# A change to a kernel

A Trainium2 kernel in Tile. Each change is traced through the code before it is run; then its result is given, and at the end why.

## The inputs

From the reference program:

~~~python
D_MODEL = 2048
BATCH = 1
SEQ = 2048
DEPTH = 1
D_MIX = D_MODEL
W_POOL = D_MIX // 2
W_LRU = D_MIX - W_POOL
POOL_WINDOWS = (2, 4, 8, 16)
N_POOL_GROUPS = len(POOL_WINDOWS)
POOL_GROUP = W_POOL // N_POOL_GROUPS
N_LRU_HEADS = 4
LRU_HEAD = W_LRU // N_LRU_HEADS
N_DIR = 2
CONV_WIDTH = 4
LRU_C = 8.0
EPS = 1e-6
kernel_name = "bidir_hybrid_pool_rglru_block"
_first_inputs = setup_inputs
_narrow_inputs = setup_inputs
~~~

The reference program's inputs, by name, type and shape:

~~~text
x: float32 [1, 2048, 2048]
c: float32 [1, 2048]
norm_g: float32 [1, 2048]
w_ada: float32 [1, 2048, 6144]
b_ada: float32 [1, 6144]
w_in: float32 [1, 2048, 4096]
b_in: float32 [1, 4096]
w_pool: float32 [1, 4, 256, 256]
b_pool: float32 [1, 4, 256]
pool_scale: float32 [1, 1024]
conv_w: float32 [1, 4, 1024]
conv_b: float32 [1, 1024]
w_gate: float32 [1, 2, 4, 256, 512]
b_gate: float32 [1, 2, 4, 512]
lru_lambda: float32 [1, 2, 1024]
out_norm_pool_g: float32 [1, 1024]
out_norm_lru_g: float32 [1, 1024]
w_out: float32 [1, 2048, 2048]
b_out: float32 [1, 2048]
final_norm_g: float32 [2048]
~~~

## The kernel

This version passes the check below.

~~~python
from collections import defaultdict
from contextlib import ExitStack
import concourse.bass as bass
import concourse.tile as tile
from concourse import mybir
from concourse._compat import with_exitstack
F32 = mybir.dt.float32
F32R = mybir.dt.float32r
AF = mybir.ActivationFunctionType
ALU = mybir.AluOpType
D = 2048
S = 2048
EPS = 1e-6
TB = 512
PAD = 8
WINDOWS = (2, 4, 8, 16)
GROUPS = [("L", 0), ("P", 3), ("L", 1), ("L", 2), ("P", 2), ("L", 3), ("P", 1), ("P", 0)]
PAIRS = [1, 4, 6, 7, 0, 2, 3, 5]
_sizes = [("norm_g", 16), ("b_ada", 48), ("b_in", 32), ("b_pool", 8), ("pool_scale", 8), ("conv_w", 32),
          ("conv_b", 8), ("b_gate", 32), ("lam", 16), ("gn_pool", 8), ("gn_lru", 8)]
VO = {}
_o = 0
for _n, _m in _sizes:
    VO[_n] = _o
    _o += _m
NV = _o
EO = {}
_o = 128
for _w in WINDOWS:
    EO[_w] = _o
    _o += _w - 1
NC = _o
@with_exitstack
def layer(ctx: ExitStack, tc: tile.TileContext, xc, xn, c, wada, win, wgate, wpool, wout, vecs, consts, bout, fng, out):
    nc = tc.nc
    pool = lambda name, bufs, **kw: ctx.enter_context(tc.tile_pool(name=name, bufs=bufs, **kw))
    one = pool("one", 1)
    s_p = pool("s", 8)
    m_p = pool("m", 3)
    raw_p = pool("raw", 7)
    big_p = pool("big", 8)
    tmp_p = pool("tmp", 10)
    gw_p = pool("gw", 1)
    uch_p = pool("uch", 1)
    dram = pool("dram", 1, space=bass.MemoryType.DRAM)
    ps_m = pool("ps_m", 5, space=bass.MemoryType.PSUM)
    ps_x = pool("ps_x", 3, space=bass.MemoryType.PSUM)
    def raw(name):
        return raw_p.tile([128, 2, TB], F32, tag="raw", name=name)
    def tmp(name):
        return tmp_p.tile([128, TB + 16], F32, tag="tmp", name=name)
    def big(name):
        return big_p.tile([128, S + 2 * PAD], F32, tag="big", name=name)
    def pm():
        return ps_m.tile([128, TB], F32, tag="pm", name="pm")
    def px():
        return ps_x.tile([128, TB], F32, tag="px", name="px")
    load = nc.sync.dma_start
    store = nc.sync.dma_start
    act = nc.scalar.activation
    vtt = nc.vector.tensor_tensor
    stt = nc.vector.scalar_tensor_tensor
    ptt = nc.gpsimd.tensor_tensor
    vec = one.tile([128, NV], F32, name="vec")
    cst = one.tile([128, NC], F32, name="cst")
    ones = one.tile([128, 128], F32, name="ones")
    epsc = one.tile([128, 1], F32, name="epsc")
    mod = one.tile([128, 48], F32, name="mod")
    sc = one.tile([128, 16], F32, name="sc")
    shv = one.tile([128, 16], F32, name="shv")
    gcol = one.tile([128, 16], F32, name="gcol")
    bias = one.tile([128, 8, 4], F32, name="bias")
    sp8 = one.tile([128, 16], F32, name="sp8")
    sp4 = one.tile([128, 16], F32, name="sp4")
    pbias = one.tile([128, 8], F32, name="pbias")
    carry = one.tile([128, 2, 2], F32, name="carry")
    ssq = one.tile([128, 16, 4], F32, name="ssq")
    rst = one.tile([128, 16], F32, name="rst")
    def V(name, i, n=1):
        return vec[:, VO[name] + i:VO[name] + i + n]
    gscr = [[dram.tile([128, 2, TB], F32, name=f"gs{g}_{t}") for t in range(4)] for g in range(8)]
    hscr = [[dram.tile([128, 2, TB], F32, name=f"hs{g}_{t}") for t in range(4)] for g in range(4)]
    yscr = [[dram.tile([128, 2, TB], F32, name=f"ys{g}_{t}") for t in range(4)] for g in range(8)]
    rscr = [dram.tile([128, TB], F32, name=f"rs{t}") for t in range(4)]
    bg = defaultdict(list)
    def at(t, fn, *a):
        bg[t].append((fn, a))
    NT1 = 256
    NT = 384
    def where1(t):
        g, i = divmod(t, 32)
        if g == 0 and i < 16:
            return 0, i % 2, i // 2
        return g, i // 8, i % 8
    def where2(t):
        i = t - NT1
        return i // 32, i // 8 % 4, i % 8
    S_t = {}
    M_t = {}
    xraw = {}
    wraw = {}
    yraw = {}
    xacc = {}
    def m_load(t):
        if t >= NT:
            return
        r = raw("xr")
        if t < NT1:
            g, tb, p = where1(t)
            load(out=r, in_=xc[tb, p])
        else:
            tb, dc, p = where2(t)
            load(out=r, in_=wout[p, dc])
        xraw[t] = r
    def m_split(t):
        if t >= NT:
            return
        r = xraw.pop(t)
        m = m_p.tile([128, 2, 2, TB], F32R, tag="m", name="m")
        mf = m.bitcast(F32)
        act(out=m[:, 0], in_=r, func=AF.Copy)
        vtt(out=m[:, 1], in0=r, in1=mf[:, 0], op=ALU.subtract)
        M_t[t] = m
        if t < 32:
            g, tb, p = where1(t)
            if tb % 2 == 0 and p == 0:
                xacc["t"] = big("xacc")
            a = xacc["t"][:, tb % 2 * 1024:tb % 2 * 1024 + 1024].rearrange("p (j t) -> p j t", j=2)
            if p == 0:
                act(out=a, in_=r, func=AF.Square)
            else:
                act(out=r, in_=r, func=AF.Square)
                ptt(out=a, in0=a, in1=r, op=ALU.add)
            if p == 7:
                ptt(out=a[:, 0], in0=a[:, 0], in1=a[:, 1], op=ALU.add)
                xacc[tb] = a[:, 0]
    def w_load(g, p):
        r = raw("wr")
        load(out=r, in_=win[g, p])
        wraw[g, p] = r
    cacc = {}
    def c_acc(g, p, r):
        if p == 0:
            cacc[g] = tmp("cacc")
        a = cacc[g][:, :TB]
        for j in range(2):
            k = 2 * p + j
            if k == 0:
                nc.vector.tensor_scalar(out=a, in0=r[:, j], scalar1=shv[:, 0:1], scalar2=None, op0=ALU.mult)
            else:
                stt(out=a, in0=r[:, j], scalar=shv[:, k:k + 1], in1=a, op0=ALU.mult, op1=ALU.add)
    def c_fin(g):
        a = cacc.pop(g)
        ps = px()
        for n in range(4):
            nc.tensor.matmul(out=ps[:, n:n + 1], lhsT=a[:, n * 128:(n + 1) * 128], rhs=ones[:, 0:1], start=True, stop=True)
        vtt(out=bias[:, g], in0=ps[:, 0:4], in1=V("b_in", 4 * g, 4), op=ALU.add)
    def w_split(g, p, with_c):
        r = wraw.pop((g, p))
        s = s_p.tile([128, 2, 2, TB], F32R, tag="s", name="s")
        sf = s.bitcast(F32)
        for j in range(2):
            k = 2 * p + j
            act(out=s[:, 0, j], in_=r[:, j], func=AF.Copy, scale=sc[:, k:k + 1])
            stt(out=s[:, 1, j], in0=r[:, j], scalar=sc[:, k:k + 1], in1=sf[:, 0, j], op0=ALU.mult, op1=ALU.subtract)
        if with_c:
            c_acc(g, p, r)
        S_t[g, p] = s
    def y_load(tb, p):
        r = raw("yr")
        load(out=r, in_=yscr[PAIRS[p]][tb])
        yraw[tb, p] = r
    def y_split(tb, p):
        r = yraw.pop((tb, p))
        s = s_p.tile([128, 2, 2, TB], F32R, tag="s", name="s")
        sf = s.bitcast(F32)
        rn = sq[GROUPS[PAIRS[p]][0]][:, tb * TB:(tb + 1) * TB]
        for j in range(2):
            vtt(out=r[:, j], in0=r[:, j], in1=rn, op=ALU.mult)
        act(out=s[:, 0], in_=r, func=AF.Copy)
        vtt(out=s[:, 1], in0=r, in1=sf[:, 0], op=ALU.subtract)
        S_t[8 + tb, p] = s
    def mm3(ps, a, asl, b, j, first, last, jb=None):
        nc.tensor.matmul(out=ps, lhsT=a[:, 0, j, asl], rhs=b[:, 0, j], start=first, stop=False)
        nc.tensor.matmul(out=ps, lhsT=a[:, 0, j, asl], rhs=b[:, 1, j], start=False, stop=False)
        nc.tensor.matmul(out=ps, lhsT=a[:, 1, j, asl], rhs=b[:, 0, j], start=False, stop=last)
    ada_t = {}
    cact = {}
    def make_cact():
        t = big("cact")[:, :D]
        load(out=t, in_=c.broadcast_to([128, D]))
        cact["t"] = t
    def cact_silu():
        act(out=cact["t"], in_=cact["t"], func=AF.Silu)
    def ada_load(i):
        t = big("ada")[:, :D]
        load(out=t, in_=wada[i])
        ada_t[i] = t
    def ada_dot(i):
        t = ada_t.pop(i)
        nc.vector.tensor_tensor_reduce(out=t, in0=t, in1=cact["t"], op0=ALU.mult, op1=ALU.add, scale=1.0, scalar=0.0,
                                       accum_out=mod[:, i:i + 1])
    def scale_fin(p):
        sl = slice(2 * p, 2 * p + 2)
        v = sc[:, sl]
        vtt(out=v, in0=mod[:, 16 + 2 * p:18 + 2 * p], in1=V("b_ada", 16 + 2 * p, 2), op=ALU.add)
        stt(out=v, in0=v, scalar=1.0, in1=V("norm_g", 2 * p, 2), op0=ALU.add, op1=ALU.mult)
    def shift_fin(i):
        vtt(out=shv[:, i:i + 1], in0=mod[:, i:i + 1], in1=V("b_ada", i), op=ALU.add)
    def rms_chain(src, n, dst):
        ps = px()
        nc.tensor.matmul(out=ps, lhsT=ones, rhs=src, start=True, stop=True)
        act(out=dst, in_=ps, func=AF.Sqrt, scale=1.0 / n, bias=epsc)
        nc.vector.reciprocal(out=dst, in_=dst)
    R_t = {}
    def x_rms(tb):
        r = tmp("rx")
        rms_chain(xacc.pop(tb), D, r[:, :TB])
        store(out=rscr[tb], in_=r[:, :TB])
        R_t[tb] = r
    def r_load(tb):
        r = tmp("rl")
        load(out=r[:, :TB], in_=rscr[tb])
        R_t[tb] = r
    u_t = {}
    g_t = {}
    sq = {}
    def u_alloc(g):
        u_t[g] = []
        for i in range(2):
            u = big(f"u{i}")
            nc.gpsimd.memset(u[:, 0:PAD], 0.0)
            nc.gpsimd.memset(u[:, PAD + S:], 0.0)
            u_t[g].append(u)
    def usl(tb):
        return slice(PAD + tb * TB, PAD + (tb + 1) * TB)
    def evac_raw(g, tb, banks):
        if g not in u_t:
            u_alloc(g)
        gr = raw("gr")
        for n, ps in enumerate(banks):
            dst = u_t[g][n][:, usl(tb)] if n < 2 else gr[:, n - 2]
            if n % 2 == 0:
                act(out=dst, in_=ps, func=AF.Copy)
            else:
                nc.vector.tensor_copy(dst, ps)
        g_t[g, tb] = gr
    def evac_fix(g, tb):
        r = R_t.pop(tb)[:, :TB]
        gr = g_t.pop((g, tb))
        for n in range(4):
            dst = u_t[g][n][:, usl(tb)] if n < 2 else gr[:, n - 2]
            ptt(out=dst, in0=dst, in1=r, op=ALU.mult)
        store(out=gscr[g][tb], in_=gr)
    def evac(g, tb, banks):
        if g not in u_t:
            u_alloc(g)
        r = R_t.pop(tb)[:, :TB]
        gr = raw("gr")
        for n, ps in enumerate(banks):
            dst = u_t[g][n][:, usl(tb)] if n < 2 else gr[:, n - 2]
            vtt(out=dst, in0=ps, in1=r, op=ALU.mult)
        store(out=gscr[g][tb], in_=gr)
    def add_bias(g, tb):
        for i in range(2):
            v = u_t[g][i][:, usl(tb)]
            act(out=v, in_=v, func=AF.Identity, bias=bias[:, g, i:i + 1])
    gw = {}
    gwr = {}
    def gw_load(h, d):
        gwr["r"] = raw("gwr")
        load(out=gwr["r"], in_=wgate[h, d])
    def gw_split():
        r = gwr.pop("r")
        w = gw_p.tile([128, 2, 2, TB], F32R, tag="gw", name="gw")
        act(out=w[:, 0], in_=r, func=AF.Copy)
        vtt(out=w[:, 1], in0=r, in1=w.bitcast(F32)[:, 0], op=ALU.subtract)
        gw["t"] = w
    def sq_alloc(kind):
        t = big("sq" + kind)[:, :S]
        nc.gpsimd.memset(t, 0.0)
        sq[kind] = t
    def lru_unit(g, h, d, tb, b, last):
        U = u_t[g]
        us = slice(PAD - 2 + tb * TB, PAD - 2 + (tb + 1) * TB)
        st = {}
        def conv():
            for i in range(2):
                q = 2 * h + i
                a = tmp("cv")[:, :TB]
                for k in range(4):
                    src = U[i][:, PAD - 2 + k + tb * TB:PAD - 2 + k + (tb + 1) * TB]
                    cw = V("conv_w", 8 * k + q)
                    if k == 0:
                        nc.vector.tensor_scalar(out=a, in0=src, scalar1=cw, scalar2=V("conv_b", q), op0=ALU.mult, op1=ALU.add)
                    else:
                        stt(out=a if k < 3 else U[i][:, us], in0=src, scalar=cw, in1=a, op0=ALU.mult, op1=ALU.add)
        def split():
            st["x"] = x = uch_p.tile([128, 2, 2, TB], F32R, tag="uch", name="uch")
            for i in range(2):
                act(out=x[:, 0, i], in_=U[i][:, us], func=AF.Copy)
                vtt(out=x[:, 1, i], in0=U[i][:, us], in1=x.bitcast(F32)[:, 0, i], op=ALU.subtract)
        def gates(i):
            for w in range(2):
                ps = px()
                m = 2 * w + i
                for j in range(2):
                    mm3(ps, gw["t"], slice(m * 128, (m + 1) * 128), st["x"], j, j == 0, j == 1)
                st["ps", w, i] = ps
        def sig(i):
            for w in range(2):
                v = tmp("ri"[w] + "g")[:, :TB]
                act(out=v, in_=st.pop(("ps", w, i)), func=AF.Sigmoid, bias=V("b_gate", (d * 4 + h) * 4 + 2 * w + i))
                st["ri"[w], i] = v
            ptt(out=st["i", i], in0=st["i", i], in1=U[i][:, us], op=ALU.mult)
        def expo():
            for i in range(2):
                q = d * 8 + 2 * h + i
                t = tmp("th")[:, :TB]
                act(out=t, in_=st["r", i], func=AF.Tanh, scale=sp4[:, q:q + 1])
                st["t", i] = t
            for i in range(2):
                q = d * 8 + 2 * h + i
                act(out=st["r", i], in_=st["r", i], func=AF.Exp, scale=sp8[:, q:q + 1])
        def scan():
            for i in range(2):
                act(out=st["t", i], in_=st["t", i], func=AF.Sqrt)
            if d == 0:
                st["h"] = raw("hf")
            for i in range(2):
                a, t, bx = st["r", i], st["t", i], st["i", i]
                stt(out=t, in0=a, scalar=1.0, in1=t, op0=ALU.add, op1=ALU.mult)
                vtt(out=bx, in0=bx, in1=t, op=ALU.mult)
                first = tb == (0 if d == 0 else 3)
                init = 0.0 if first else carry[:, d, i:i + 1]
                if d == 0:
                    o = st["h"][:, i]
                    nc.vector.tensor_tensor_scan(out=o, data0=a, data1=bx, initial=init, op0=ALU.mult, op1=ALU.add)
                    end = o[:, TB - 1:TB]
                else:
                    o = t
                    nc.vector.tensor_tensor_scan(out=o[:, ::-1], data0=a[:, ::-1], data1=bx[:, ::-1], initial=init,
                                                 op0=ALU.mult, op1=ALU.add)
                    end = o[:, 0:1]
                if tb != (3 if d == 0 else 0):
                    nc.vector.tensor_copy(carry[:, d, i:i + 1], end)
            if d == 0:
                store(out=hscr[h][tb], in_=st["h"])
        def reload():
            st["hf"] = raw("hl")
            load(out=st["hf"], in_=hscr[h][tb])
            st["g"] = raw("gl")
            load(out=st["g"], in_=gscr[g][tb])
        def merge():
            hf, gr = st["hf"], st["g"]
            for i in range(2):
                ptt(out=hf[:, i], in0=hf[:, i], in1=st["t", i], op=ALU.add)
                act(out=gr[:, i], in_=gr[:, i], func=AF.Silu, bias=bias[:, g, 2 + i:3 + i])
            for i in range(2):
                stt(out=gr[:, i], in0=hf[:, i], scalar=V("gn_lru", 2 * h + i), in1=gr[:, i], op0=ALU.mult, op1=ALU.mult)
                act(out=hf[:, i], in_=hf[:, i], func=AF.Square)
                v = sq["L"][:, tb * TB:(tb + 1) * TB]
                ptt(out=v, in0=v, in1=hf[:, i], op=ALU.add)
            store(out=yscr[g][tb], in_=gr)
            if last:
                del u_t[g]
        if d == 0:
            at(b, conv)
        at(b, split)
        at(b + 1, gates, 0)
        at(b + 2, sig, 0)
        at(b + 2, gates, 1)
        at(b + 3, sig, 1)
        at(b + 3, expo)
        at(b + 4, scan)
        if d == 1:
            at(b + 3, reload)
            at(b + 5, merge)
    def pool_unit(g, q, tb, b, last):
        w = WINDOWS[q]
        lo = w // 2
        hi = w - lo - 1
        st = {}
        def sums():
            if tb == 0:
                r = raw("pwr")
                load(out=r[:, :, :256], in_=wpool[q])
                pw = raw_p.tile([128, 2, 2, 256], F32R, tag="raw", name="pw")
                act(out=pw[:, 0], in_=r[:, :, :256], func=AF.Copy)
                vtt(out=pw[:, 1], in0=r[:, :, :256], in1=pw.bitcast(F32)[:, 0], op=ALU.subtract)
                gw["p"] = pw
            U = u_t[g]
            st["x"] = x = uch_p.tile([128, 2, 2, TB], F32R, tag="uch", name="uch")
            for i in range(2):
                t = tmp("pt")
                n = TB + w - 2
                o = PAD + tb * TB - lo
                eng = vtt
                eng(out=t[:, :n], in0=U[i][:, o:o + n], in1=U[i][:, o + 1:o + 1 + n], op=ALU.add)
                k = 2
                while k < w:
                    n -= k
                    eng(out=t[:, :n], in0=t[:, :n], in1=t[:, k:k + n], op=ALU.add)
                    k *= 2
                t = t[:, :TB]
                if tb == 0:
                    vtt(out=t[:, :lo], in0=t[:, :lo], in1=cst[:, EO[w]:EO[w] + lo], op=ALU.mult)
                if tb == 3 and hi:
                    vtt(out=t[:, TB - hi:], in0=t[:, TB - hi:], in1=cst[:, EO[w] + lo:EO[w] + lo + hi], op=ALU.mult)
                stt(out=t, in0=t, scalar=1.0 / w, in1=U[i][:, usl(tb)], op0=ALU.mult, op1=ALU.subtract)
                act(out=x[:, 0, i], in_=t, func=AF.Copy)
                vtt(out=x[:, 1, i], in0=t, in1=x.bitcast(F32)[:, 0, i], op=ALU.subtract)
            if last:
                del u_t[g]
        def mix():
            for m in range(2):
                ps = px()
                for j in range(2):
                    mm3(ps, gw["p"], slice(m * 128, (m + 1) * 128), st["x"], j, j == 0, j == 1)
                st["ps", m] = ps
            st["g"] = raw("gl")
            load(out=st["g"], in_=gscr[g][tb])
        def fin():
            gr = st["g"]
            for m in range(2):
                c_ = 2 * q + m
                y = tmp("py")[:, :TB]
                act(out=y, in_=st.pop(("ps", m)), func=AF.Identity, scale=V("pool_scale", c_), bias=pbias[:, c_:c_ + 1])
                st["y", m] = y
            for m in range(2):
                act(out=gr[:, m], in_=gr[:, m], func=AF.Silu, bias=bias[:, g, 2 + m:3 + m])
            for m in range(2):
                y = st["y", m]
                stt(out=gr[:, m], in0=y, scalar=V("gn_pool", 2 * q + m), in1=gr[:, m], op0=ALU.mult, op1=ALU.mult)
                act(out=y, in_=y, func=AF.Square)
                v = sq["P"][:, tb * TB:(tb + 1) * TB]
                ptt(out=v, in0=v, in1=y, op=ALU.add)
            store(out=yscr[g][tb], in_=gr)
        at(b, sums)
        at(b + 1, mix)
        at(b + 2, fin)
    def softplus():
        t = tmp("sp")
        lam = V("lam", 0, 16)
        e, s, s2, q = (t[:, 16 * i:16 * i + 16] for i in range(4))
        act(out=e, in_=lam, func=AF.Abs)
        act(out=e, in_=e, func=AF.Exp, scale=-1.0)
        nc.vector.tensor_scalar(out=s, in0=e, scalar1=2.0, scalar2=None, op0=ALU.add)
        nc.vector.reciprocal(out=s, in_=s)
        vtt(out=s, in0=s, in1=e, op=ALU.mult)
        vtt(out=s2, in0=s, in1=s, op=ALU.mult)
        nc.vector.tensor_scalar(out=q, in0=s2, scalar1=2.0 / 17, scalar2=2.0 / 15, op0=ALU.mult, op1=ALU.add)
        for k in (13, 11, 9, 7, 5, 3, 1):
            vtt(out=q, in0=q, in1=s2, op=ALU.mult)
            nc.vector.tensor_scalar(out=q, in0=q, scalar1=2.0 / k, scalar2=None, op0=ALU.add)
        vtt(out=q, in0=q, in1=s, op=ALU.mult)
        nc.vector.tensor_scalar(out=e, in0=lam, scalar1=-1.0, scalar2=0.0, op0=ALU.mult, op1=ALU.max)
        vtt(out=q, in0=q, in1=e, op=ALU.add)
        nc.vector.tensor_scalar(out=sp8, in0=q, scalar1=-8.0, scalar2=None, op0=ALU.mult)
        nc.vector.tensor_scalar(out=sp4, in0=q, scalar1=4.0, scalar2=None, op0=ALU.mult)
        vtt(out=pbias, in0=V("b_pool", 0, 8), in1=V("pool_scale", 0, 8), op=ALU.mult)
    o_t = {}
    fin = {}
    def o_load(tb, t):
        o = big("o")[:, :D]
        load(out=o, in_=xn[(4 * tb + t) * 128:(4 * tb + t + 1) * 128])
        o_t[tb, t] = o
    def o_add(tb, t):
        o = o_t[tb, t]
        ptt(out=o, in0=o, in1=fin["gb"], op=ALU.add)
    def rows_load():
        fin["gb"] = gw_p.tile([128, D], F32, tag="gw", name="gb")
        load(out=fin["gb"], in_=bout.broadcast_to([128, D]))
        fin["fg"] = uch_p.tile([128, D], F32, tag="uch", name="fg")
        load(out=fin["fg"], in_=fng.broadcast_to([128, D]))
    def gate_rows(i):
        if i == 0:
            fin["gate"] = big("gate")[:, :D]
        t = tmp("dg")
        for j in range(4):
            k = 4 * i + j
            nc.vector.tensor_scalar(out=t[:, j * 128:(j + 1) * 128], in0=cst[:, 0:128], scalar1=gcol[:, k:k + 1], scalar2=None,
                                    op0=ALU.mult)
        ps = px()
        nc.tensor.matmul(out=ps, lhsT=ones, rhs=t[:, :TB], start=True, stop=True)
        nc.vector.tensor_copy(fin["gate"][:, i * TB:(i + 1) * TB], ps)
        if i == 3:
            ptt(out=fin["gb"], in0=fin["gb"], in1=fin["gate"], op=ALU.mult)
    def out_evac(tb, dc, banks):
        ds = slice(dc * TB, (dc + 1) * TB)
        for t, ps in enumerate(banks):
            v = tmp("ov")[:, :TB]
            o = o_t[tb, t]
            vtt(out=v, in0=ps, in1=fin["gate"][:, ds], op=ALU.mult)
            vtt(out=o[:, ds], in0=o[:, ds], in1=v, op=ALU.add)
            act(out=v, in_=o[:, ds], func=AF.Square, accum_out=ssq[:, 4 * tb + t, dc:dc + 1])
    def out_row(tb, t):
        i = 4 * tb + t
        o = o_t.pop((tb, t))
        s = ssq[:, i]
        r = rst[:, i:i + 1]
        vtt(out=s[:, 0:2], in0=s[:, 0:2], in1=s[:, 2:4], op=ALU.add)
        vtt(out=r, in0=s[:, 0:1], in1=s[:, 1:2], op=ALU.add)
        act(out=r, in_=r, func=AF.Sqrt, scale=1.0 / D, bias=epsc)
        nc.vector.reciprocal(out=r, in_=r)
        stt(out=o, in0=o, scalar=r, in1=fin["fg"], op0=ALU.mult, op1=ALU.mult)
        store(out=out[i * 128:(i + 1) * 128], in_=o)
    LA = 5
    for i in range(16):
        at(12 + i, ada_load, i)
        at(16 + i, ada_dot, i)
        at(16 + i, shift_fin, i)
    at(20, softplus)
    at(15, x_rms, 0)
    at(16, evac_fix, 0, 0)
    at(16, x_rms, 1)
    at(17, evac_fix, 0, 1)
    at(22, x_rms, 2)
    at(30, x_rms, 3)
    def c_again(g, p):
        c_acc(g, p, wraw.pop((g, p)))
    for g, b in ((0, 33), (1, 42)):
        for p in range(8):
            at(b + p - 3, w_load, g, p)
            at(b + p, c_again, g, p)
        at(b + 8, c_fin, g)
    for tb in range(4):
        at(42, add_bias, 0, tb)
        at(max(52, 32 + 8 * tb + 8), add_bias, 1, tb)
    for g in range(2, 8):
        at(32 * g, c_fin, g)
        for tb in range(4):
            at(32 * g + 8 * tb + 8, add_bias, g, tb)
    for g in range(1, 8):
        for tb in range(4):
            at(32 * g + 8 * tb + 4, r_load, tb)
    at(98, make_cact)
    at(102, cact_silu)
    for i in range(16):
        at(102 + 2 * i, ada_load, 32 + i)
        at(103 + 2 * i, ada_dot, 32 + i)
    def gate_fin():
        vtt(out=gcol, in0=mod[:, 32:48], in1=V("b_ada", 32, 16), op=ALU.add)
    at(134, gate_fin)
    L_START = {0: (43, 68), 2: (98, 123), 3: (149, 174), 5: (200, 225)}
    at(68, sq_alloc, "L")
    at(70, sq_alloc, "P")
    for g, (f, r) in L_START.items():
        h = GROUPS[g][1]
        at(f - 3, gw_load, h, 0)
        at(f, gw_split)
        at(r - 3, gw_load, h, 1)
        at(r, gw_split)
    P_START = {1: (71, 77, 83, 89), 4: (164, 170, 177, 183), 6: (209, 221, 228, 234), 7: (240, 246, 250, 256)}
    units = []
    for g, (f, r) in L_START.items():
        for i in range(4):
            units.append((f + 6 * i, "L", g, 0, i, False))
            units.append((r + 6 * i, "L", g, 1, 3 - i, i == 3))
    for g, bs in P_START.items():
        for tb, b in enumerate(bs):
            units.append((b, "P", g, 0, tb, tb == 3))
    for tb in range(4):
        for i in range(4):
            at(NT1 + 32 * tb + 3 + i, o_load, tb, i)
            at(NT1 + 32 * tb + 4 + i, o_add, tb, i)
    def start_unit(u):
        b, kind, g, d, tb, last = u
        if kind == "L":
            lru_unit(g, GROUPS[g][1], d, tb, b, last)
        else:
            pool_unit(g, GROUPS[g][1], tb, b, last)
    rn_at = [(246, 0, "P"), (250, 0, "L")] + [(256 + 2 * tb + k, tb, kind) for tb in (1, 2, 3) for k, kind in enumerate("PL")]
    def rn(tb, kind):
        v = sq[kind][:, tb * TB:(tb + 1) * TB]
        rms_chain(v, S // 2, v)
    for t, tb, kind in rn_at:
        at(t, rn, tb, kind)
    at(258, rows_load)
    for i in range(4):
        at(258 + i // 2, gate_rows, i)
    nc.gpsimd.memset(ones, 1.0)
    nc.gpsimd.memset(epsc, EPS)
    make_cact()
    load(out=vec, in_=vecs)
    ada_load(16)
    ada_load(17)
    w_load(0, 0)
    m_load(0)
    m_load(1)
    ada_load(18)
    ada_load(19)
    load(out=cst, in_=consts)
    cact_silu()
    def s_step(p):
        ada_dot(16 + 2 * p)
        ada_dot(17 + 2 * p)
        scale_fin(p)
        w_split(0, p, False)
    s_step(0)
    m_split(0)
    m_split(1)
    banks = {}
    for t in range(NT):
        if t < 16:
            if t % 2 == 0:
                p = t // 2
                if p + 1 < 8:
                    w_load(0, p + 1)
                m_load(t + 2)
                m_load(t + 3)
                if p + 2 < 8:
                    ada_load(16 + 2 * p + 4)
                    ada_load(16 + 2 * p + 5)
            if t >= 14:
                m_load(t + 4)
        else:
            m_load(t + 4)
        if t < NT1:
            g, tb, p = where1(t)
            key = (g, tb)
            sk = g
            if t >= 24 and t % 32 >= 24 and g < 7:
                w_load(g + 1, p)
        else:
            tb, dc, p = where2(t)
            key = (8 + tb, dc)
            sk = 8 + tb
        if t < 14:
            if t % 2 == 0:
                s_step(t // 2 + 1)
        m_split(t + 2)
        if 25 <= t < NT1 and (t - 25) % 32 < 8 and (t - 25) // 32 < 7:
            w_split((t - 25) // 32 + 1, (t - 25) % 32, t >= 57)
        if t >= 249 and (t - 249) % 32 < 8 and (t - 249) // 32 < 4:
            y_load((t - 249) // 32, (t - 249) % 32)
            y_split((t - 249) // 32, (t - 249) % 32)
        if p == 0:
            if t == 0:
                banks[key] = [px(), px(), px(), pm()]
            else:
                banks[key] = [px(), px(), px(), pm()] if t >= NT1 and dc % 2 else [pm() for _ in range(4)]
        bk = banks[key]
        s, m = S_t[sk, p], M_t.pop(t)
        for n in range(4):
            for j in range(2):
                mm3(bk[n], s, slice(n * 128, (n + 1) * 128), m, j, p == 0 and j == 0, p == 7 and j == 1)
        if t >= NT1 and dc == 3 or t < NT1 and tb == 3:
            del S_t[sk, p]
        if p == 7:
            del banks[key]
            if t < 16:
                evac_raw(g, tb, bk)
            elif t < NT1:
                evac(g, tb, bk)
            else:
                out_evac(tb, dc, bk)
                if dc == 3:
                    for i in range(4):
                        out_row(tb, i)
        for u in units:
            if u[0] == t:
                start_unit(u)
        for fn, a in bg.pop(t, ()):
            fn(*a)
_INS = ["xc", "xn", "c", "wada", "win", "wgate", "wpool", "wout", "vecs", "consts", "bout", "fng"]
def _lay_out(x, c, norm_g, w_ada, b_ada, w_in, b_in, w_pool, b_pool, pool_scale, conv_w, conv_b, w_gate, b_gate,
             lru_lambda, out_norm_pool_g, out_norm_lru_g, w_out, b_out, final_norm_g):
    import numpy as np
    a = {}
    a["xn"] = x[0]
    a["xc"] = x[0].reshape(4, TB, 8, 2, 128).transpose(0, 2, 4, 3, 1)
    a["c"] = c
    a["wada"] = w_ada[0].T.reshape(48, 128, D)
    cols = []
    for kind, i in GROUPS:
        u = 1024 + 256 * i if kind == "L" else 256 * i
        cols += [slice(u, u + 256), slice(2048 + u, 2048 + u + 256)]
    w = np.concatenate([w_in[0][:, s] for s in cols], axis=1)
    a["win"] = w.reshape(8, 2, 128, 8, 512).transpose(3, 0, 2, 1, 4)
    bi = np.concatenate([b_in[0][s] for s in cols])
    a["wgate"] = w_gate[0].reshape(2, 4, 2, 128, 512).transpose(1, 0, 3, 2, 4)
    a["wpool"] = w_pool[0].reshape(4, 2, 128, 256).transpose(0, 2, 1, 3)
    rows = []
    for g in PAIRS:
        kind, i = GROUPS[g]
        r = 1024 + 256 * i if kind == "L" else 256 * i
        rows.append(w_out[0][r:r + 256].reshape(2, 128, 4, 512).transpose(2, 1, 0, 3))
    a["wout"] = np.stack(rows)
    parts = {"norm_g": norm_g, "b_ada": b_ada, "b_in": bi, "b_pool": b_pool, "pool_scale": pool_scale, "conv_w": conv_w,
             "conv_b": conv_b, "b_gate": b_gate, "lam": lru_lambda, "gn_pool": out_norm_pool_g, "gn_lru": out_norm_lru_g}
    a["vecs"] = np.concatenate([parts[n].reshape(m, 128).T for n, m in _sizes], axis=1)
    k = np.zeros((128, NC), np.float32)
    k[:, :128] = np.eye(128, dtype=np.float32)
    for w_ in WINDOWS:
        lo = w_ // 2
        hi = w_ - lo - 1
        for t in range(lo):
            k[:, EO[w_] + t] = w_ / (t + hi + 1)
        for t in range(hi):
            k[:, EO[w_] + lo + t] = w_ / (lo + hi - t)
    a["consts"] = k
    a["bout"] = b_out
    a["fng"] = final_norm_g.reshape(1, D)
    return {n: np.ascontiguousarray(v) for n, v in a.items()}
def kernel(**inputs):
    import concourse.bacc as bacc
    from concourse.bass_utils import run_bass_kernel_spmd
    nc = bacc.Bacc("TRN2", target_bir_lowering=False, num_devices=1, dynamic_dma_scratch_size=1024)
    laid = _lay_out(**inputs)
    arrays, args = {}, []
    for name in _INS:
        a = laid[name]
        arrays[f"in_{name}_dram"] = a
        args.append(nc.dram_tensor(f"in_{name}_dram", a.shape, mybir.dt.from_np(a.dtype), kind="ExternalInput").ap())
    args.append(nc.dram_tensor("out_0_dram", (S, D), F32, kind="ExternalOutput").ap())
    with tile.TileContext(nc) as tc:
        layer(tc, *args)
    r = run_bass_kernel_spmd(nc, [arrays], core_ids=[0])
    return r.results[0]["out_0_dram"].reshape(1, S, D)
~~~

## The check

Each version is built for the chip and then run in the instruction-level simulator with its race detector on. The run must end, and the outputs must be finite and agree with the reference within bounds. A version can fail by a data race, a semaphore race, a deadlock, NaN or inf, wrong values, a read of memory that it has not written, or a refusal by the build. The simulator fills memory that was never written with NaN and refuses most reads of bytes that still belong to an earlier tile. Tile gives a tile its slot at its first write; tiles of one tag take their slots in the order in which the code first writes them, while other ready work may be reordered; a deadlock over slots is found when the kernel is built.

## Change 1, to the kernel above

~~~diff
--- before.py
+++ after.py
@@ -60,7 +60,6 @@
     act = nc.scalar.activation
     vtt = nc.vector.tensor_tensor
     stt = nc.vector.scalar_tensor_tensor
-    ptt = nc.gpsimd.tensor_tensor
     vec = one.tile([128, NV], F32, name="vec")
     cst = one.tile([128, NC], F32, name="cst")
     ones = one.tile([128, 128], F32, name="ones")
@@ -69,7 +68,7 @@
     sc = one.tile([128, 16], F32, name="sc")
     shv = one.tile([128, 16], F32, name="shv")
     gcol = one.tile([128, 16], F32, name="gcol")
-    bias = one.tile([128, 8, 4], F32, name="bias")
+    bias = one.tile([128, 4], F32, name="bias")
     sp8 = one.tile([128, 16], F32, name="sp8")
     sp4 = one.tile([128, 16], F32, name="sp4")
     pbias = one.tile([128, 8], F32, name="pbias")
@@ -81,6 +80,7 @@
     gscr = [[dram.tile([128, 2, TB], F32, name=f"gs{g}_{t}") for t in range(4)] for g in range(8)]
     hscr = [[dram.tile([128, 2, TB], F32, name=f"hs{g}_{t}") for t in range(4)] for g in range(4)]
     yscr = [[dram.tile([128, 2, TB], F32, name=f"ys{g}_{t}") for t in range(4)] for g in range(8)]
+    xscr = [[dram.tile([128, 2, TB], F32, name=f"xs{t}_{p}") for p in range(8)] for t in range(4)]
     rscr = [dram.tile([128, TB], F32, name=f"rs{t}") for t in range(4)]
     bg = defaultdict(list)
     def at(t, fn, *a):
@@ -107,7 +107,7 @@
         r = raw("xr")
         if t < NT1:
             g, tb, p = where1(t)
-            load(out=r, in_=xc[tb, p])
+            load(out=r, in_=xc[tb, p] if g < 2 else xscr[tb][p])
         else:
             tb, dc, p = where2(t)
             load(out=r, in_=wout[p, dc])
@@ -116,55 +116,75 @@
         if t >= NT:
             return
         r = xraw.pop(t)
-        m = m_p.tile([128, 2, 2, TB], F32R, tag="m", name="m")
+        if 32 <= t < 64:
+            modulate(t, r)
+        if t == NT - 1:
+            m = big_p.tile([128, 2, 2, TB], F32R, tag="big", name="ml")
+        else:
+            m = m_p.tile([128, 2, 2, TB], F32R, tag="m", name="m")
         mf = m.bitcast(F32)
         act(out=m[:, 0], in_=r, func=AF.Copy)
         vtt(out=m[:, 1], in0=r, in1=mf[:, 0], op=ALU.subtract)
         M_t[t] = m
         if t < 32:
-            g, tb, p = where1(t)
-            if tb % 2 == 0 and p == 0:
-                xacc["t"] = big("xacc")
-            a = xacc["t"][:, tb % 2 * 1024:tb % 2 * 1024 + 1024].rearrange("p (j t) -> p j t", j=2)
-            if p == 0:
-                act(out=a, in_=r, func=AF.Square)
-            else:
-                act(out=r, in_=r, func=AF.Square)
-                ptt(out=a, in0=a, in1=r, op=ALU.add)
-            if p == 7:
-                ptt(out=a[:, 0], in0=a[:, 0], in1=a[:, 1], op=ALU.add)
-                xacc[tb] = a[:, 0]
+            squares(t, r)
+    def modulate(t, r):
+        g, tb, p = where1(t)
+        if p == 0:
+            r_load(tb)
+        rr = R_t[tb][:, :TB]
+        for j in range(2):
+            k = 2 * p + j
+            stt(out=r[:, j], in0=r[:, j], scalar=sc[:, k:k + 1], in1=rr, op0=ALU.mult, op1=ALU.mult)
+            act(out=r[:, j], in_=r[:, j], func=AF.Identity, bias=shv[:, k:k + 1])
+        store(out=xscr[tb][p], in_=r)
+    def squares(t, r):
+        g, tb, p = where1(t)
+        if tb % 2 == 0 and p == 0:
+            xacc["t"] = big("xacc")
+        a = xacc["t"][:, tb % 2 * 1024:tb % 2 * 1024 + 1024].rearrange("p (j t) -> p j t", j=2)
+        if p == 0:
+            act(out=a, in_=r, func=AF.Square)
+        else:
+            act(out=r, in_=r, func=AF.Square)
+            vtt(out=a, in0=a, in1=r, op=ALU.add)
+        if p == 7:
+            vtt(out=a[:, 0], in0=a[:, 0], in1=a[:, 1], op=ALU.add)
+            xacc[tb] = a[:, 0]
     def w_load(g, p):
         r = raw("wr")
         load(out=r, in_=win[g, p])
         wraw[g, p] = r
     cacc = {}
-    def c_acc(g, p, r):
+    def c_acc(p):
+        r = wraw.pop((0, p))
         if p == 0:
-            cacc[g] = tmp("cacc")
-        a = cacc[g][:, :TB]
+            cacc[0] = tmp("cacc")
+        a = cacc[0][:, :TB]
         for j in range(2):
             k = 2 * p + j
             if k == 0:
                 nc.vector.tensor_scalar(out=a, in0=r[:, j], scalar1=shv[:, 0:1], scalar2=None, op0=ALU.mult)
             else:
                 stt(out=a, in0=r[:, j], scalar=shv[:, k:k + 1], in1=a, op0=ALU.mult, op1=ALU.add)
-    def c_fin(g):
-        a = cacc.pop(g)
+    def c_fin():
+        a = cacc.pop(0)
         ps = px()
         for n in range(4):
             nc.tensor.matmul(out=ps[:, n:n + 1], lhsT=a[:, n * 128:(n + 1) * 128], rhs=ones[:, 0:1], start=True, stop=True)
-        vtt(out=bias[:, g], in0=ps[:, 0:4], in1=V("b_in", 4 * g, 4), op=ALU.add)
-    def w_split(g, p, with_c):
+        vtt(out=bias, in0=ps[:, 0:4], in1=V("b_in", 0, 4), op=ALU.add)
+    def w_split(g, p):
         r = wraw.pop((g, p))
         s = s_p.tile([128, 2, 2, TB], F32R, tag="s", name="s")
         sf = s.bitcast(F32)
-        for j in range(2):
-            k = 2 * p + j
-            act(out=s[:, 0, j], in_=r[:, j], func=AF.Copy, scale=sc[:, k:k + 1])
-            stt(out=s[:, 1, j], in0=r[:, j], scalar=sc[:, k:k + 1], in1=sf[:, 0, j], op0=ALU.mult, op1=ALU.subtract)
-        if with_c:
-            c_acc(g, p, r)
+        if g:
+            act(out=s[:, 0], in_=r, func=AF.Copy)
+            vtt(out=s[:, 1], in0=r, in1=sf[:, 0], op=ALU.subtract)
+        else:
+            for j in range(2):
+                v = sc[:, 2 * p + j:2 * p + j + 1]
+                act(out=s[:, 0, j], in_=r[:, j], func=AF.Copy, scale=v)
+                stt(out=s[:, 1, j], in0=r[:, j], scalar=v, in1=sf[:, 0, j], op0=ALU.mult, op1=ALU.subtract)
         S_t[g, p] = s
     def y_load(tb, p):
         r = raw("yr")
@@ -184,12 +204,53 @@
         nc.tensor.matmul(out=ps, lhsT=a[:, 0, j, asl], rhs=b[:, 0, j], start=first, stop=False)
         nc.tensor.matmul(out=ps, lhsT=a[:, 0, j, asl], rhs=b[:, 1, j], start=False, stop=False)
         nc.tensor.matmul(out=ps, lhsT=a[:, 1, j, asl], rhs=b[:, 0, j], start=False, stop=last)
+    def step(bk, sk, p, m, tiles, by_j=False):
+        s = S_t[sk, p]
+        for n, j in [(n, j) for j in range(2) for n in tiles] if by_j else [(n, j) for n in tiles for j in range(2)]:
+            mm3(bk[n], s, slice(n * 128, (n + 1) * 128), m, j, p == 0 and j == 0, p == 7 and j == 1)
     ada_t = {}
     cact = {}
+    H = D // 2
     def make_cact():
         t = big("cact")[:, :D]
         load(out=t, in_=c.broadcast_to([128, D]))
         cact["t"] = t
+    def first_halves():
+        t = cact["t"] = big("cact")[:, :D]
+        a = ada_t[16] = big("ada")[:, :D]
+        for h in range(2):
+            hs = slice(h * H, (h + 1) * H)
+            load(out=t[:, hs], in_=c[:, hs].broadcast_to([128, H]))
+            load(out=a[:, hs], in_=wada[16, :, hs])
+        load(out=vec, in_=vecs)
+        r = wraw[0, 0] = raw("wr")
+        x = xraw[0] = raw("xr")
+        for j in range(2):
+            load(out=r[:, j], in_=win[0, 0, :, j])
+            load(out=x[:, j], in_=xc[0, 0, :, j])
+            if j == 0:
+                ada_load(17)
+        for h in range(2):
+            hs = slice(h * H, (h + 1) * H)
+            act(out=t[:, hs], in_=t[:, hs], func=AF.Silu)
+            nc.vector.tensor_tensor_reduce(out=a[:, hs], in0=a[:, hs], in1=t[:, hs], op0=ALU.mult, op1=ALU.add, scale=1.0,
+                                           scalar=0.0, accum_out=mod[:, 16:17] if h == 0 else rst[:, 0:1])
+        vtt(out=mod[:, 16:17], in0=mod[:, 16:17], in1=rst[:, 0:1], op=ALU.add)
+        ada_t.pop(16)
+        s_t = S_t[0, 0] = s_p.tile([128, 2, 2, TB], F32R, tag="s", name="s")
+        m = M_t[0] = m_p.tile([128, 2, 2, TB], F32R, tag="m", name="m")
+        sf, mf = s_t.bitcast(F32), m.bitcast(F32)
+        for j in range(2):
+            if j:
+                ada_dot(17)
+            act(out=m[:, 0, j], in_=x[:, j], func=AF.Copy)
+            vtt(out=m[:, 1, j], in0=x[:, j], in1=mf[:, 0, j], op=ALU.subtract)
+            v = sc[:, j:j + 1]
+            vtt(out=v, in0=mod[:, 16 + j:17 + j], in1=V("b_ada", 16 + j), op=ALU.add)
+            stt(out=v, in0=v, scalar=1.0, in1=V("norm_g", j), op0=ALU.add, op1=ALU.mult)
+            act(out=s_t[:, 0, j], in_=r[:, j], func=AF.Copy, scale=v)
+            stt(out=s_t[:, 1, j], in0=r[:, j], scalar=v, in1=sf[:, 0, j], op0=ALU.mult, op1=ALU.subtract)
+        squares(0, x)
     def cact_silu():
         act(out=cact["t"], in_=cact["t"], func=AF.Silu)
     def ada_load(i):
@@ -240,31 +301,33 @@
         gr = raw("gr")
         for n, ps in enumerate(banks):
             dst = u_t[g][n][:, usl(tb)] if n < 2 else gr[:, n - 2]
-            if n % 2 == 0:
-                act(out=dst, in_=ps, func=AF.Copy)
-            else:
-                nc.vector.tensor_copy(dst, ps)
+            act(out=dst, in_=ps, func=AF.Copy)
         g_t[g, tb] = gr
     def evac_fix(g, tb):
         r = R_t.pop(tb)[:, :TB]
         gr = g_t.pop((g, tb))
         for n in range(4):
             dst = u_t[g][n][:, usl(tb)] if n < 2 else gr[:, n - 2]
-            ptt(out=dst, in0=dst, in1=r, op=ALU.mult)
+            vtt(out=dst, in0=dst, in1=r, op=ALU.mult)
         store(out=gscr[g][tb], in_=gr)
     def evac(g, tb, banks):
         if g not in u_t:
             u_alloc(g)
-        r = R_t.pop(tb)[:, :TB]
         gr = raw("gr")
         for n, ps in enumerate(banks):
             dst = u_t[g][n][:, usl(tb)] if n < 2 else gr[:, n - 2]
-            vtt(out=dst, in0=ps, in1=r, op=ALU.mult)
+            act(out=dst, in_=ps, func=AF.Identity, bias=V("b_in", 4 * g + n))
         store(out=gscr[g][tb], in_=gr)
-    def add_bias(g, tb):
+    def add_bias(tb):
         for i in range(2):
-            v = u_t[g][i][:, usl(tb)]
-            act(out=v, in_=v, func=AF.Identity, bias=bias[:, g, i:i + 1])
+            v = u_t[0][i][:, usl(tb)]
+            act(out=v, in_=v, func=AF.Identity, bias=bias[:, i:i + 1])
+    def silu(g, gr):
+        if g == 0:
+            for i in range(2):
+                act(out=gr[:, i], in_=gr[:, i], func=AF.Silu, bias=bias[:, 2 + i:3 + i])
+        else:
+            act(out=gr, in_=gr, func=AF.Silu)
     gw = {}
     gwr = {}
     def gw_load(h, d):
@@ -292,7 +355,7 @@
                     src = U[i][:, PAD - 2 + k + tb * TB:PAD - 2 + k + (tb + 1) * TB]
                     cw = V("conv_w", 8 * k + q)
                     if k == 0:
-                        nc.vector.tensor_scalar(out=a, in0=src, scalar1=cw, scalar2=V("conv_b", q), op0=ALU.mult, op1=ALU.add)
+                        act(out=a, in_=src, func=AF.Identity, scale=cw, bias=V("conv_b", q))
                     else:
                         stt(out=a if k < 3 else U[i][:, us], in0=src, scalar=cw, in1=a, op0=ALU.mult, op1=ALU.add)
         def split():
@@ -312,7 +375,7 @@
                 v = tmp("ri"[w] + "g")[:, :TB]
                 act(out=v, in_=st.pop(("ps", w, i)), func=AF.Sigmoid, bias=V("b_gate", (d * 4 + h) * 4 + 2 * w + i))
                 st["ri"[w], i] = v
-            ptt(out=st["i", i], in0=st["i", i], in1=U[i][:, us], op=ALU.mult)
+            vtt(out=st["i", i], in0=st["i", i], in1=U[i][:, us], op=ALU.mult)
         def expo():
             for i in range(2):
                 q = d * 8 + 2 * h + i
@@ -353,14 +416,14 @@
             load(out=st["g"], in_=gscr[g][tb])
         def merge():
             hf, gr = st["hf"], st["g"]
-            for i in range(2):
-                ptt(out=hf[:, i], in0=hf[:, i], in1=st["t", i], op=ALU.add)
-                act(out=gr[:, i], in_=gr[:, i], func=AF.Silu, bias=bias[:, g, 2 + i:3 + i])
+            silu(g, gr)
+            for i in range(2):
+                vtt(out=hf[:, i], in0=hf[:, i], in1=st["t", i], op=ALU.add)
             for i in range(2):
                 stt(out=gr[:, i], in0=hf[:, i], scalar=V("gn_lru", 2 * h + i), in1=gr[:, i], op0=ALU.mult, op1=ALU.mult)
                 act(out=hf[:, i], in_=hf[:, i], func=AF.Square)
                 v = sq["L"][:, tb * TB:(tb + 1) * TB]
-                ptt(out=v, in0=v, in1=hf[:, i], op=ALU.add)
+                vtt(out=v, in0=v, in1=hf[:, i], op=ALU.add)
             store(out=yscr[g][tb], in_=gr)
             if last:
                 del u_t[g]
@@ -427,14 +490,13 @@
                 y = tmp("py")[:, :TB]
                 act(out=y, in_=st.pop(("ps", m)), func=AF.Identity, scale=V("pool_scale", c_), bias=pbias[:, c_:c_ + 1])
                 st["y", m] = y
-            for m in range(2):
-                act(out=gr[:, m], in_=gr[:, m], func=AF.Silu, bias=bias[:, g, 2 + m:3 + m])
+            silu(g, gr)
             for m in range(2):
                 y = st["y", m]
                 stt(out=gr[:, m], in0=y, scalar=V("gn_pool", 2 * q + m), in1=gr[:, m], op0=ALU.mult, op1=ALU.mult)
                 act(out=y, in_=y, func=AF.Square)
                 v = sq["P"][:, tb * TB:(tb + 1) * TB]
-                ptt(out=v, in0=v, in1=y, op=ALU.add)
+                vtt(out=v, in0=v, in1=y, op=ALU.add)
             store(out=yscr[g][tb], in_=gr)
         at(b, sums)
         at(b + 1, mix)
@@ -467,7 +529,7 @@
         o_t[tb, t] = o
     def o_add(tb, t):
         o = o_t[tb, t]
-        ptt(out=o, in0=o, in1=fin["gb"], op=ALU.add)
+        vtt(out=o, in0=o, in1=fin["gb"], op=ALU.add)
     def rows_load():
         fin["gb"] = gw_p.tile([128, D], F32, tag="gw", name="gb")
         load(out=fin["gb"], in_=bout.broadcast_to([128, D]))
@@ -485,55 +547,46 @@
         nc.tensor.matmul(out=ps, lhsT=ones, rhs=t[:, :TB], start=True, stop=True)
         nc.vector.tensor_copy(fin["gate"][:, i * TB:(i + 1) * TB], ps)
         if i == 3:
-            ptt(out=fin["gb"], in0=fin["gb"], in1=fin["gate"], op=ALU.mult)
-    def out_evac(tb, dc, banks):
+            vtt(out=fin["gb"], in0=fin["gb"], in1=fin["gate"], op=ALU.mult)
+    def out_evac(tb, dc, banks, tiles):
         ds = slice(dc * TB, (dc + 1) * TB)
-        for t, ps in enumerate(banks):
+        for t in tiles:
             v = tmp("ov")[:, :TB]
             o = o_t[tb, t]
-            vtt(out=v, in0=ps, in1=fin["gate"][:, ds], op=ALU.mult)
+            vtt(out=v, in0=banks[t], in1=fin["gate"][:, ds], op=ALU.mult)
             vtt(out=o[:, ds], in0=o[:, ds], in1=v, op=ALU.add)
             act(out=v, in_=o[:, ds], func=AF.Square, accum_out=ssq[:, 4 * tb + t, dc:dc + 1])
-    def out_row(tb, t):
+    def out_row(tb, t, parts):
         i = 4 * tb + t
         o = o_t.pop((tb, t))
         s = ssq[:, i]
         r = rst[:, i:i + 1]
-        vtt(out=s[:, 0:2], in0=s[:, 0:2], in1=s[:, 2:4], op=ALU.add)
-        vtt(out=r, in0=s[:, 0:1], in1=s[:, 1:2], op=ALU.add)
+        vtt(out=s[:, 0:1], in0=s[:, 0:1], in1=s[:, 1:2], op=ALU.add)
+        vtt(out=s[:, 0:1], in0=s[:, 0:1], in1=s[:, 2:3], op=ALU.add)
+        vtt(out=r, in0=s[:, 0:1], in1=s[:, 3:4], op=ALU.add)
         act(out=r, in_=r, func=AF.Sqrt, scale=1.0 / D, bias=epsc)
         nc.vector.reciprocal(out=r, in_=r)
-        stt(out=o, in0=o, scalar=r, in1=fin["fg"], op0=ALU.mult, op1=ALU.mult)
-        store(out=out[i * 128:(i + 1) * 128], in_=o)
+        n = D // parts
+        for q in range(parts):
+            ds = slice(q * n, (q + 1) * n)
+            stt(out=o[:, ds], in0=o[:, ds], scalar=r, in1=fin["fg"][:, ds], op0=ALU.mult, op1=ALU.mult)
+            store(out=out[i * 128:(i + 1) * 128, ds], in_=o[:, ds])
     LA = 5
     for i in range(16):
-        at(12 + i, ada_load, i)
-        at(16 + i, ada_dot, i)
-        at(16 + i, shift_fin, i)
+        b = 17 + i * 4 // 3
+        at(b - 4, ada_load, i)
+        at(b, ada_dot, i)
+        at(b, shift_fin, i)
     at(20, softplus)
-    at(15, x_rms, 0)
-    at(16, evac_fix, 0, 0)
-    at(16, x_rms, 1)
-    at(17, evac_fix, 0, 1)
-    at(22, x_rms, 2)
-    at(30, x_rms, 3)
-    def c_again(g, p):
-        c_acc(g, p, wraw.pop((g, p)))
-    for g, b in ((0, 33), (1, 42)):
-        for p in range(8):
-            at(b + p - 3, w_load, g, p)
-            at(b + p, c_again, g, p)
-        at(b + 8, c_fin, g)
+    for tb, b in enumerate((17, 18, 24, 32)):
+        at(b, x_rms, tb)
+        at(b + 1 + tb % 2, evac_fix, 0, tb)
+    for p in range(8):
+        at(35 + p, w_load, 0, p)
+        at(38 + p, c_acc, p)
+    at(46, c_fin)
     for tb in range(4):
-        at(42, add_bias, 0, tb)
-        at(max(52, 32 + 8 * tb + 8), add_bias, 1, tb)
-    for g in range(2, 8):
-        at(32 * g, c_fin, g)
-        for tb in range(4):
-            at(32 * g + 8 * tb + 8, add_bias, g, tb)
-    for g in range(1, 8):
-        for tb in range(4):
-            at(32 * g + 8 * tb + 4, r_load, tb)
+        at(46, add_bias, tb)
     at(98, make_cact)
     at(102, cact_silu)
     for i in range(16):
@@ -542,7 +595,7 @@
     def gate_fin():
         vtt(out=gcol, in0=mod[:, 32:48], in1=V("b_ada", 32, 16), op=ALU.add)
     at(134, gate_fin)
-    L_START = {0: (43, 68), 2: (98, 123), 3: (149, 174), 5: (200, 225)}
+    L_START = {0: (47, 72), 2: (98, 123), 3: (149, 174), 5: (200, 225)}
     at(68, sq_alloc, "L")
     at(70, sq_alloc, "P")
     for g, (f, r) in L_START.items():
@@ -551,7 +604,7 @@
         at(f, gw_split)
         at(r - 3, gw_load, h, 1)
         at(r, gw_split)
-    P_START = {1: (71, 77, 83, 89), 4: (164, 170, 177, 183), 6: (209, 221, 228, 234), 7: (240, 246, 250, 256)}
+    P_START = {1: (75, 81, 87, 93), 4: (164, 170, 177, 183), 6: (209, 221, 228, 234), 7: (240, 246, 250, 256)}
     units = []
     for g, (f, r) in L_START.items():
         for i in range(4):
@@ -563,7 +616,7 @@
     for tb in range(4):
         for i in range(4):
             at(NT1 + 32 * tb + 3 + i, o_load, tb, i)
-            at(NT1 + 32 * tb + 4 + i, o_add, tb, i)
+            at(NT1 + 32 * tb + 4 + i - (i > 2), o_add, tb, i)
     def start_unit(u):
         b, kind, g, d, tb, last = u
         if kind == "L":
@@ -576,29 +629,21 @@
         rms_chain(v, S // 2, v)
     for t, tb, kind in rn_at:
         at(t, rn, tb, kind)
-    at(258, rows_load)
+    at(257, rows_load)
     for i in range(4):
-        at(258 + i // 2, gate_rows, i)
+        at(257 + i // 2, gate_rows, i)
     nc.gpsimd.memset(ones, 1.0)
     nc.gpsimd.memset(epsc, EPS)
-    make_cact()
-    load(out=vec, in_=vecs)
-    ada_load(16)
-    ada_load(17)
-    w_load(0, 0)
-    m_load(0)
+    first_halves()
     m_load(1)
     ada_load(18)
     ada_load(19)
     load(out=cst, in_=consts)
-    cact_silu()
     def s_step(p):
         ada_dot(16 + 2 * p)
         ada_dot(17 + 2 * p)
         scale_fin(p)
-        w_split(0, p, False)
-    s_step(0)
-    m_split(0)
+        w_split(0, p)
     m_split(1)
     banks = {}
     for t in range(NT):
@@ -631,7 +676,7 @@
                 s_step(t // 2 + 1)
         m_split(t + 2)
         if 25 <= t < NT1 and (t - 25) % 32 < 8 and (t - 25) // 32 < 7:
-            w_split((t - 25) // 32 + 1, (t - 25) % 32, t >= 57)
+            w_split((t - 25) // 32 + 1, (t - 25) % 32)
         if t >= 249 and (t - 249) % 32 < 8 and (t - 249) // 32 < 4:
             y_load((t - 249) // 32, (t - 249) % 32)
             y_split((t - 249) // 32, (t - 249) % 32)
@@ -641,23 +686,27 @@
             else:
                 banks[key] = [px(), px(), px(), pm()] if t >= NT1 and dc % 2 else [pm() for _ in range(4)]
         bk = banks[key]
-        s, m = S_t[sk, p], M_t.pop(t)
-        for n in range(4):
-            for j in range(2):
-                mm3(bk[n], s, slice(n * 128, (n + 1) * 128), m, j, p == 0 and j == 0, p == 7 and j == 1)
-        if t >= NT1 and dc == 3 or t < NT1 and tb == 3:
+        if t < NT - 4:
+            step(bk, sk, p, M_t.pop(t), range(4), t == 0)
+        if t < NT - 4 and (t >= NT1 and dc == 3 or t < NT1 and tb == 3):
             del S_t[sk, p]
         if p == 7:
             del banks[key]
-            if t < 16:
+            if t < 32:
                 evac_raw(g, tb, bk)
             elif t < NT1:
                 evac(g, tb, bk)
-            else:
-                out_evac(tb, dc, bk)
+            elif t < NT - 1:
+                out_evac(tb, dc, bk, range(4))
                 if dc == 3:
                     for i in range(4):
-                        out_row(tb, i)
+                        at(t + 2 + i, out_row, tb, i, 1)
+            else:
+                for i in range(4):
+                    for q in range(4, 8):
+                        step(bk, sk, q, M_t[t - 7 + q], (i,))
+                    out_evac(tb, dc, bk, (i,))
+                    out_row(tb, i, 4 if i == 3 else 2)
         for u in units:
             if u[0] == t:
                 start_unit(u)
~~~

### Trace

**Step 1. The hunks, in order.**
- `ptt` is removed, and its callers use `vtt`, so those adds and multiplies move from GpSimd to VectorE.
- `bias` shrinks from `[128, 8, 4]` to `[128, 4]`, and only group 0 uses it.
- `xscr` is new: 32 DRAM tiles of `[128, 2, 512]`. `m_load` reads them for groups 2 to 7.
- `m_split` calls `modulate` for t in 32..63. Tile 383 is placed in tag "big" as `ml`. `squares` is split out.
- `c_acc` and `c_fin` serve group 0 only. `w_split` scales for g == 0 only.
- `step` and `first_halves` are new. The latter uses tags big, raw, s and m, plus `rst[:, 0:1]`.
- `evac_raw` covers t < 32, and `evac` adds `b_in` straight from PSUM. `add_bias` and `silu` change to match.
- In `lru_unit`, conv tap 0 moves to ScalarE and merge is reordered. `out_evac` and `out_row` take subsets.
- The schedules move: shift loads and dots, `x_rms`, `evac_fix`, `c_acc`, `c_fin`, L_START[0], P_START[1], `rows_load`, `gate_rows`.
- The main loop defers tiles 380..383 to the final tick.

**Step 2. `ptt` callers.** Each former `ptt(` in the diff has a `vtt(` in its place: squares, evac_fix, sig, merge, pool fin, o_add and gate_rows. Their operands are SBUF tiles, which VectorE reads and writes. No use of the old name is left among these.

**Step 3. `first_halves`.** Are all bytes written before they are read?
- `t` and `a` are loaded in halves, `r` and `x` by j, and `vec` before `V(...)`.
- `accum_out` goes to `mod[:, 16:17]` for h = 0 and to `rst[:, 0:1]` for h = 1, and the `vtt` adds them. `ada_dot(17)` runs in pass j = 1, before `mod[:, 17:18]` is read.
- `c[:, hs].broadcast_to([128, H])` is `[1, 1024]` to `[128, 1024]`. `win[0, 0, :, j]` is `[128, 512]`.
- `S_t[0, 0]` and `M_t[0]` are both complete before `step` at t = 0, and `s_step` then starts at p = 1 with dots 18 and 19. This closes.

**Step 4. Slots of tag "big" around t = 14.** Could eight slots be exceeded in a circle?
- At t = 14 live tiles are cact, xacc (first), xacc (second, from `m_split(16)`), two u tiles for group 0, and ada 0 and 1. That is seven, and ada 2 at t = 15 makes eight.
- At t = 17 the list `bg[17]` holds `ada_dot(0)`, then `ada_load(3)`, then `x_rms(0)`. The dot frees a slot before the load needs one.
- At 18 `ada_dot(1)` precedes `ada_load(4)`. `x_rms(1)` then frees the first xacc.

No circle is seen.

**Step 5. Timing of the rms values.** Tile tb 0, p 7 of group 0 is t = 14, split at loop t = 12, so `xacc[0]` exists at 17. `x_rms` runs at 17, 18, 24, 32 and `evac_fix` at 18, 20, 25, 34. The evacuations are at 14, 15, 23 and 31. `r_load(tb)` from `modulate` comes at loop t = 30, 38, 46, 54, after `rscr[tb]` is stored at 17, 18, 24, 32. R_t entries are popped before they are replaced (18 < 30, 20 < 38, 25 < 46, 34 < 54). Ordered.

**Step 6. `modulate` and `shv`.** Is every column of `shv` written before `modulate` reads it?
- Reader: `act(out=r[:, j], in_=r[:, j], func=AF.Identity, bias=shv[:, k:k + 1])` with `k = 2 * p + j`. `m_split(t + 2)` calls it, in the loop body ahead of `for fn, a in bg.pop(t, ()):`.
- Tile 32 + p of the first block (tb = 0) is split at loop t = 30 + p.
- Writer: `at(b, shift_fin, i)` with `b = 17 + i * 4 // 3`, in the bg part at the end of tick b. A writer is in time only if b ≤ 29 + p.
- First trip, p = 0: columns 0 and 1, b = 17 and 18, limit 29. In time.
- Middle trip, p = 4: columns 8 and 9, b = 27 and 29, limit 33. In time.
- p = 6: columns 12 and 13, b = 33 and 34, limit 35. In time.
- Last trip, p = 7: columns 14 and 15, limit 36. Column 14 has b = 17 + 56 // 3 = 17 + 18 = 35, in time. Column 15 has b = 17 + 60 // 3 = 37, one tick late.

At loop t = 37, `m_split(39)` runs: `where1(39)` gives g = 1, tb = 0, p = 7, and `modulate` reads `shv[:, 14:15]` and then `shv[:, 15:16]`. Only later in that tick does `bg[37]` run `ada_dot(15)` and `shift_fin(15)`.

**Step 7. Does anything else write column 15?** `shv` is allocated once in pool "one". Its only writer is `shift_fin`, one column at a time, and no memset covers it. The tile holds its slot from the writes of columns 0 to 14, but that does not write the bytes of column 15, which hold the fill. Tile derives its dependencies from the order of the code: the read has no earlier writer to wait for, and the later `shift_fin(15)` becomes a write after a read. Reordering cannot mend it. ScalarE applies the bias in `func(scale * in + bias)`, as the Trainium skill's ScalarE page states, so tile 39's j = 1 half would become NaN. It would then enter `xscr[0][7]` and the matmuls of groups 1 to 7.

**Step 8. The tail.** Tiles 380, 381 and 382 use the three m slots and 383 uses `ml` in big: 8192 bytes in a slot of 2064 × 4 = 8256. At t = 383 `M_t[t - 7 + q]` gives 380..383 for q = 4..7. `S_t[11, 4..7]` is not deleted, because of `t < NT - 4`. Big tiles then are gate, four o tiles, and `ml`, with the two sq tiles last used by the y_split at t = 352: at most eight. `out_row` for tb 2 runs at 353..356 and `o_load` for tb 3 at 355..358, also within eight. Closed.

**Step 9. Remaining places.**
- `bias` is written at 46 by `c_fin`, before the four `add_bias` calls in the same list and the unit at 47.
- `w_load(0, p)` at 35 + p precedes `c_acc(p)` at 38 + p.
- `o_add` for i = 3 moves to tick 262, where `o_load` was registered earlier in the list.
- `rows_load` at 257 precedes `gate_rows` at 257. The gw and uch tiles have their last earlier readers in the mix at 257; that list puts the P unit's mix after the registered `rows_load`, yet the passing order had 258. `gw["p"]` is a raw tile, so gw is free, but `fg` takes the one uch slot while mix at 257 still reads `st["x"]`.

**Step 10. Correction to step 9, on the list order.** `units` start at t = 256 through `start_unit`, which appends mix for 257 to `bg[257]` after `rows_load`, already registered. So `fg` is first written in code before the last reader of `uch`. The store of `fg` waits for the release of the earlier uch tile, which depends on mix. Mix needs PE and px slots: `gate_rows(0)` and `gate_rows(1)` come before it in code and take px, then evacuate to `gate` without touching `fg`. The `fg` load waits, and mix's own `load(out=st["g"], ...)` comes later in code, but mix's matmuls need only `gw["p"]` and `st["x"]`, ready from 256. They can run and free the slot, so no circle is shown.

**Step 11. Weighing.** The finding of step 6 is certain on every schedule: column 15 of `shv` is read before its only writer. It is a read of never-written memory first; NaN follows from it. The deadlock suspicion in step 10 is only possible and finds no closed cycle. The forecast is a failure by the unwritten read at tile 39.

Verdict before the run: it reads memory that it has not written, or goes out of bounds (chance of passing: 4 in 100).

### Result

The version read memory that it had not written, or went out of bounds.

~~~text
RuntimeError: Attempt to read data for sbuf tensor shv_93 (id: 12) accessed memory that's uninitialized
~~~

## Trying a fix

Step 6 found it, with step 7: the message's tensor `shv_93` is `shv`, and the likely unwritten bytes are column 15, read at loop t = 37 before `shift_fin(15)`. A repair must run that writer by tick 36; capping `b` moves its load and dot along, and nothing else.

~~~diff
--- before.py
+++ after.py
@@ -574,5 +574,5 @@
     LA = 5
     for i in range(16):
-        b = 17 + i * 4 // 3
+        b = min(17 + i * 4 // 3, 36)
         at(b - 4, ada_load, i)
         at(b, ada_dot, i)
~~~

Column 15 is now written in `bg[36]`, before `m_split(39)` at loop t = 37; columns 0 to 14 keep their ticks, all in time. `ada_load(15)` moves to tick 32, where cact, the second xacc, two u tiles and ada 12 to 15 make exactly eight big slots. A fault hidden behind tick 37 remains possible: the raw slots near 39 and the uch slot at 257 are tight, yet no circle appears in either. Chance of passing: 86 in 100.

The patched version passed the check.

The run confirms that `b` capped at 36 for column 15 ends the unwritten read, and that the big, raw and uch slots named in the forecast hold. Only the load, the dot and the writer of column 15 moved, so the run also bears out that column as the one at fault. The patched version was not run on a chip. The patch cures the fault. It gives up one tick of the spread: the last three shift loads stand at 30, 31 and 32. Starting the formula at 16 would also meet the limit, untried.

## Why change 1 failed

The rule comes from the code: a read that stands ahead of the only writer in code order has no writer to wait for, so the order of the lines decides. Before the change nothing read `shv` as early: `shift_fin` stood at `16 + i`, done by 31, and its first reader `c_again` at 33.

A chip would be harmed too (not run): the bias would be whatever those bytes held, stored into `xscr[0][7]` and used by groups 1 to 7.

The trace in hindsight. The forecast was right, and by the real cause. Steps 6 and 7 decided it, and both hold.

Step 9 first names the mix at 257 as the last reader of the gw tile and then corrects itself: mix reads `gw["p"]`, a raw tile, and the gw tile is last read by `gates` at 245. Step 10 has a false word, "The store of `fg` waits"; the code has `load(out=fin["fg"], in_=fng.broadcast_to([128, D]))`, a load into the tile. Step 8 puts the last use of both sq tiles at t = 352. That holds for `sq["L"]`, but `y_split` reads `sq["P"]` only for p = 0 to 3, so its last use is at t = 348; the bound of eight stands. The other counts in steps 4, 5, 8 and 9 recount correctly.

A deadlock over slots is found at the build, and the failing run stopped at a read in the simulator, so its build had already settled the slot doubts of steps 4 and 10. The patched version keeps the early shift loads, the tail and `rows_load` as they were and passes the whole check. Step 7's NaN was never observed, since the run stopped at the read.

To carry over. When a change gives a per-column value an earlier reader or slows its writers, compare the tick of each column, the last above all, with its first read, counting where in the tick each of the two runs.
